# A change to a kernel

A Trainium2 kernel in raw Bass for eight cores. Each change is traced through the code before it is run; then its result is given, and at the end why.

## The inputs

From the reference program:

~~~python
D_MODEL = 1024
BATCH = 8
SEQ = 2048
DEPTH = 2
N_MIXERS = 4
GROUP_WIDTH = D_MODEL // N_MIXERS
D_MIX = N_MIXERS * GROUP_WIDTH
CONV_WIDTH = 31
POOL_WINDOWS = (2, 4, 8, 16)
POOL_GROUP = GROUP_WIDTH // len(POOL_WINDOWS)
SGU_HEADS = 4
SGU_HEAD_DIM = GROUP_WIDTH // SGU_HEADS
SGU_CHUNK = 128
ATT_HEADS = 4
HEAD_DIM = GROUP_WIDTH // ATT_HEADS
KV_DIM = HEAD_DIM
ROPE_DIM = HEAD_DIM // 4
ROPE_THETA = 500000.0
CMP_BLOCK = 32
CMP_STRIDE = 16
SLC_BLOCK = 64
N_SELECT = 8
N_LOCAL = 2
WINDOW = 512
Q_BLOCK = 128
N_BRANCH = 3
D_FF = 4 * D_MODEL
NORM_EPS = 1e-6
NEG_INF = -1e30
FORCE_SCORE = 1e9
IN_WIDTHS = (GROUP_WIDTH, GROUP_WIDTH, GROUP_WIDTH, GROUP_WIDTH, GROUP_WIDTH, ATT_HEADS * HEAD_DIM, KV_DIM, KV_DIM, KV_DIM, KV_DIM, KV_DIM, KV_DIM, ATT_HEADS * N_BRANCH)
D_IN = 5 * GROUP_WIDTH + ATT_HEADS * HEAD_DIM + 6 * KV_DIM + ATT_HEADS * N_BRANCH
def setup_inputs(seed: int = 0) -> dict:
    key = jax.random.key(seed)
    keys = iter(jax.random.split(key, 32))
    f32 = jnp.float32
    L = DEPTH
    def nrm(shape, scale):
        return jax.random.normal(next(keys), shape, f32) * scale
    def gain(shape):
        return 1.0 + nrm(shape, 0.05)
    x = jax.random.normal(next(keys), (BATCH, SEQ, D_MODEL), f32)
    positions = jnp.arange(SEQ, dtype=jnp.int32)[None, :] + jax.random.randint(next(keys), (BATCH, 1), 0, 4096, dtype=jnp.int32)
    return {
        'x': x,
        'positions': positions,
        'pre_mix_norm': gain((L, D_MODEL)),
        'post_mix_norm': gain((L, D_MODEL)),
        'pre_ffn_norm': gain((L, D_MODEL)),
        'post_ffn_norm': gain((L, D_MODEL)),
        'w_in': nrm((L, D_MODEL, D_IN), D_MODEL ** -0.5),
        'conv_w': nrm((L, CONV_WIDTH, GROUP_WIDTH), CONV_WIDTH ** -0.5),
        'conv_b': nrm((L, GROUP_WIDTH), 0.02),
        'conv_ln_g': gain((L, GROUP_WIDTH)),
        'conv_ln_b': nrm((L, GROUP_WIDTH), 0.02),
        'pool_w': nrm((L, len(POOL_WINDOWS), POOL_GROUP, POOL_GROUP), POOL_GROUP ** -0.5),
        'pool_scale': 1.0 + nrm((L, GROUP_WIDTH), 0.1),
        'sgu_ln_g': gain((L, GROUP_WIDTH)),
        'sgu_ln_b': nrm((L, GROUP_WIDTH), 0.02),
        'sgu_w': nrm((L, SGU_HEADS, SGU_CHUNK, SGU_CHUNK), SGU_CHUNK ** -0.5),
        'sgu_b': 1.0 + nrm((L, SGU_HEADS, SGU_CHUNK), 0.05),
        'cmp_k_pe': nrm((L, CMP_BLOCK, KV_DIM), 0.1),
        'cmp_k_w1': nrm((L, CMP_BLOCK * KV_DIM, KV_DIM), (CMP_BLOCK * KV_DIM) ** -0.5),
        'cmp_k_w2': nrm((L, KV_DIM, KV_DIM), KV_DIM ** -0.5),
        'cmp_v_pe': nrm((L, CMP_BLOCK, KV_DIM), 0.1),
        'cmp_v_w1': nrm((L, CMP_BLOCK * KV_DIM, KV_DIM), (CMP_BLOCK * KV_DIM) ** -0.5),
        'cmp_v_w2': nrm((L, KV_DIM, KV_DIM), KV_DIM ** -0.5),
        'w_out': nrm((L, D_MIX, D_MODEL), D_MIX ** -0.5),
        'ffn_w1': nrm((L, D_MODEL, D_FF), D_MODEL ** -0.5),
        'ffn_w2': nrm((L, D_FF, D_MODEL), D_FF ** -0.5),
    }
~~~

## The kernel

This version passes the check below. Parts that the changes do not touch are left out, as marked.

~~~python
import math
import numpy as np
from contextlib import ExitStack
import concourse.bass as bass
import concourse.mybir as mybir
from concourse.bass_utils import run_bass_kernel_spmd
F32 = mybir.dt.float32
BF16 = mybir.dt.bfloat16
I32 = mybir.dt.int32
AF = mybir.ActivationFunctionType
ALU = mybir.AluOpType
AX = mybir.AxisListType
S = 2048
D = 1024
NG = 4
DIN = 1932
DFF = 4096
L = 2
NU = L * NG
# ... lines 20 to 24 left out
class Signal:
# ... lines 26 to 30 left out
    def inc(self, *event):
        self.count += self.by
        self.values[event] = self.count
        return self.sem, self.by
    def at(self, *event):
        return self.sem, self.values.get(event, self.by)
    def last(self):
        return self.sem, self.count
# ... lines 39 to 42 left out
    def wait_ge(self, sem, value):
        if self.seen.get(id(sem), 0) < value:
            self.seen[id(sem)] = value
            self.engine.wait_ge(sem, value)
def merged(*threads):
    heads = [[next(t), t] for t in threads]
    while heads:
        head = min(heads, key=lambda h: h[0])
        try:
            head[0] = next(head[1])
        except StopIteration:
            heads.remove(head)
# ... lines 55 to 83 left out
PARAM_SHAPES = {
    "p_cols": [128, L * 18], "post": [L, 2, D], "chan": [L, 1280],
    "w_a": [L, 2, 128, 4 * 384], "w_b": [L, 2, 128, 4 * 396], "w_feat": [L, 5, 128, 2048],
    "conv_pk": [L, 128, 4096], "pool_wd": [L, 128, 256], "sgu_wT": [L, 128, 512], "sgu_b": [L, 512],
    "cmp_pe": [128, L, 32], "cmp_w1": [L, 128, 2048], "cmp_w2": [128, L, 64],
    "w_out": [L, 4, 128, 2048], "ffn_w1": [L, 16, 128, 2048], "ffn_w2": [L, 16, 128, 2048],
# ... lines 90 to 97 left out
NWS = 7
# ... lines 99 to 114 left out
FIRST = [sum(len(STEPS[v % NG]) for v in range(u)) for u in range(NU + 1)]
# ... lines 116 to 140 left out
def mixer_plan(u):
# ... lines 142 to 150 left out
    for n in range(ns + LAG):
# ... lines 152 to 156 left out
        if 0 < u < NU - 1 and n - 1 in N1_SQ or u and n == CONV_AT[2]:
# ... lines 158 to 173 left out
MIX = [mixer_plan(u) for u in range(NU)]
FFN = Plan([(None, 4.0)] + [(("w1", n), 1.73) for n in range(32)] + [(("w2", n), 0.865) for n in range(64)])
# ... lines 176 to 181 left out
            return t0 + (t1 - t0) * (p - p0) / (p1 - p0)
def mt(u, name, k, after=0):
    p = MIX[u].end[name, k] if after else MIX[u].begin[name, k]
    return (joined(p) if u == 1 else u - 0.12 + p) + 1e-4 * after
def nt(u, k, after=0):
    return mt(u - 1, "s", k, after)
def ft(v, name, k, after=0):
    b, e = (v + 1 if v else 0.88), v + 2
    return b + (e - b) * FFN.end[name, k] + 1e-4 * after if after else b + (e - b) * FFN.begin[name, k]
def xt(v, k):
    return v + 2.055 + 0.02 * k if v < NU - 1 else ft(v, "w2", 60 + k, 3)
def fp(v, name, k, share):
    return ft(v, name, k) + share * (ft(v, name, k, 1) - ft(v, name, k))
def build_program(tables):
    nc = bass.Bass("TRN2", target_bir_lowering=False, dynamic_dma_scratch_size=4096)
    def din(name, shape, dt=F32):
        return nc.dram_tensor(name, list(shape), dt, kind="ExternalInput").ap()
    x_d = din("x", [S, D])
    pos_d = din("positions", [128, 17], I32)
    P = {n: din(n, s) for n, s in PARAM_SHAPES.items()}
    C = {n: din(n, s) for n, s in CONST_SHAPES.items()}
# ... lines 203 to 208 stand in the diff
        def signal(name, by=1):
            return Signal(st.enter_context(nc.semaphore(name)), tables.setdefault(name, {}), by)
        def dma_signal(name):
            return signal(name, 16)
        ps = st.enter_context(nc.psum_tensor("ps", [128, 8, 512], F32))
        psb = ps[:].rearrange("p b n -> p (b n)").bitcast(BF16).rearrange("p (b n) -> p b n", b=8)
        xm = sb("xm", [128, 4, D])
        xf = sb("xf", [128, 4, D])
        hT = sb("hT", [128, 8, 512], BF16)
        hT2 = sb("hT2", [128, 8, 512], BF16)
        hn = sb("hn", [128, 4, D], BF16)
        fT = sb("fT", [128, 32, 512], BF16)
        ws = sb("ws", [128, NWS, 2048], BF16)
        wm = sb("wm", [128, NWM, 2048], BF16)
        yb = sb("yb", [128, 4, 512])
        wpk = sb("wpk", [128, 8, 8, 64], BF16)
        RG = sb("RG", [128, 8 * 270], BF16)
        gT = sb("gT", [128, 2, 544], BF16)
        kslc = sb("kslc", [128, S], BF16)
        kwin = sb("kwin", [128, S], BF16)
        vaug = sb("vaug", [128, 16, 2, 65], BF16)
# ... lines 230 to 247 left out
        peT = sb("peT", [128, L, 32], BF16)
        w2kv = sb("w2kv", [128, L, 64], BF16)
        cols = sb("cols", [128, L, 18])
# ... lines 251 to 294 left out
            return tmpA[:, k // 2, 256 * (k % 2):256 * (k % 2) + 256]
        def ffn_in(u):
            return (hT[:].rearrange("p c t -> p (c t)") if u else fTflat[:, 24 * 512:32 * 512]).rearrange("p (i d) -> p i d", i=4)
        def head_bank(u):
            return 4 if u == 1 else 0
        def conv_bank(u):
            return 0 if u else 4
        otmp = RG[:, 1024:2048].bitcast(F32).rearrange("p (h t d) -> p h t d", h=2, t=4)
        y2 = fT[:, 20:28, :].rearrange("p n t -> p (n t)").bitcast(F32).rearrange("p (i c) -> p i c", i=4)
        r2 = fT[:, 28:32, :].rearrange("p n t -> p (n t)").bitcast(F32).rearrange("p (i c) -> p i c", i=2)
        cosT, sinT, nsinT = trig[:, 0], trig[:, 1], trig[:, 2]
        invwin, invcnt = invp[:, 0:2], invp[:, 2:34].rearrange("p (c t) -> p c t", c=2)
        sgub = kwin[96:97, 0:512]
        sgub4 = sgub.rearrange("p (h t) -> p h t", h=4)
        const_in = dma_signal("const_in")
        pos_in = dma_signal("pos_in")
        ident_in = dma_signal("ident_in")
        mask_in = dma_signal("mask_in")
        param_in = dma_signal("param_in")
        wpk_in = dma_signal("wpk_in")
        bc_in = dma_signal("bc_in")
        post_in = [dma_signal(f"post_in{n}") for n in range(2)]
# ... lines 317 to 322 stand in the diff
        x2_out = [dma_signal(f"x2_out{n}") for n in range(4)]
        gcopy = [dma_signal(f"gcopy{ch}") for ch in range(2)]
        gcopy_p = [dma_signal(f"gcopy_p{ch}") for ch in range(2)]
        gcopy_a = [dma_signal(f"gcopy_a{ch}") for ch in range(2)]
        pe_hn = signal("pe_hn")
        pe_tok = signal("pe_tok")
        pe_feat = signal("pe_feat")
        pe_qk = signal("pe_qk")
        pe_cmp = signal("pe_cmp")
        pe_cq = signal("pe_cq")
        pe_cp = signal("pe_cp")
        pe_conv = signal("pe_conv")
        pe_ct = signal("pe_ct")
        pe_pool = signal("pe_pool")
        pe_sgu = signal("pe_sgu")
        pe_sel = signal("pe_sel")
        pe_s = signal("pe_s")
        pe_pv = signal("pe_pv")
        pe_ot = signal("pe_ot")
        pe_out = signal("pe_out")
        pe_w1 = signal("pe_w1")
        pe_w2 = signal("pe_w2")
# ... lines 345 to 391 left out
        def second(v):
            if v < NU - 1:
                return [divmod(n, 4) for n in range(64)]
            return [divmod(n, 4) for n in range(36)] + [(j, ti) for ti in range(4) for j in range(9, 16)]
        T, A, V, G_ = nc.tensor, nc.scalar, nc.vector, nc.gpsimd
        def rows(u, i):
            t0 = (4 * (u % NG) + i) * 128
            return slice(t0, t0 + 128)
        def early(u, k):
            return u == 0 and k >= 4
        def turn(u, k):
            return NPIECE * u + k - (10 if u else 0)
        def piece(u, k):
            if early(u, k):
                return fTflat[:, 2048 * ((k - 4) % 6):2048 * ((k - 4) % 6 + 1)]
            return wm[:, turn(u, k) % NWM, :]
        def piece_in(u, k):
            return fm_in[(k - 4) % 6] if early(u, k) else wm_in[turn(u, k) % NWM]
        def user(u, k):
            if early(u, k):
                return (0, k - 6) if k >= 10 else None
            n = turn(u, k) - NWM
# ... lines 414 to 419 stand in the diff
        def wait_copy(q, u, ch):
            q.wait_ge(*dve_feat.at(u, 2 * ch + 1))
            if u:
                q.wait_ge(*pe_conv.at(u - 1, 1))
                q.wait_ge(*pe_ot.at(u - 1))
        def sync_program():
            q = Queue(nc.sync)
            dma = nc.sync.dma_start
            def load_x(u, i, what):
                if what == "n1":
                    if u == 1:
                        q.wait_ge(*dve_hn.at(0, "mix", i))
                    elif u:
                        q.wait_ge(*x1_out[i].at(u - 2))
                        q.wait_ge(*dve_hn.at(u - 2, "ffn", i))
                elif u < NU - 1:
                    q.wait_ge(*dve_hn.at(u + 1, "mix", i))
                else:
                    q.wait_ge(*x1_out[i].at(u - 1))
                if u >= NG:
                    q.wait_ge(*x2_out[i].at(u - NG))
                src = x_d if u < NG else x2_d
                dma(out=xm[:, i, :], in_=src[rows(u, i), :]).then_inc(*xm_in[i].inc(what, u))
            def mixer():
                yield -1.0
                dma(out=posi[:], in_=pos_d).then_inc(*pos_in.inc())
# ... lines 446 to 450 left out
                for u in range(NU):
                    g = u % NG
                    for ch in range(2):
                        yield mt(u, "feat", 2 * ch + 1, 3)
                        wait_copy(q, u, ch)
                        for s in range(4):
                            for b in range(2):
                                dma(out=G[32 * s:32 * s + 32, 4 * ch + b, :], in_=gP[32 * b:32 * b + 32, ch, s % 2, s // 2:s // 2 + 270]).then_inc(*gcopy[ch].inc(u))
                    if u == 0:
                        dma(out=bc[:].rearrange("p a c -> p (a c)"), in_=P["chan"][0].partition_broadcast(128)).then_inc(*bc_in.inc(0))
                    if 0 < u < NU - 1:
# ... lines 462 to 464 left out
                    if u == 0:
                        yield mt(u, "s", 0)
                        for w in range(2):
                            dma(out=gpost[:, w, :], in_=P["post"][0, w].partition_broadcast(128)).then_inc(*post_in[w].inc(0))
                    if u == NG - 1:
# ... lines 470 to 472 left out
                        dma(out=bc[:].rearrange("p a c -> p (a c)"), in_=P["chan"][1].partition_broadcast(128)).then_inc(*bc_in.inc(1))
# ... lines 474 to 476 left out
                    if u:
                        yield from tail(u)
                    if u == NG - 1:
                        dma(out=gpost[:, 0, :], in_=P["post"][1, 0].partition_broadcast(128)).then_inc(*post_in[0].inc(1))
            def tail(u):
                for i in range(4):
                    yield mt(u, "out", 2 * i + 1, 6)
                    q.wait_ge(*dve_x.at(u, i))
                    dma(out=x1_d[u // NG, rows(u, i), :], in_=xm[:, i, :]).then_inc(*x1_out[i].inc(u))
            def feed():
                for v in range(NU):
                    for i in range(4):
                        yield ft(v, "w2", 8 + 4 * i)
                        if v:
                            q.wait_ge(*x2_out[i].at(v - 1))
                        q.wait_ge(*x1_out[i].at(v))
                        dma(out=xf[:, i, :], in_=x1_d[v // NG, rows(v, i), :]).then_inc(*xf_in[i].inc(v))
            def finish():
                for v in range(NU):
                    for i in range(4):
                        yield xt(v, i) + 1e-3
                        q.wait_ge(*dve_x2.at(v, i))
                        dst = x2_d if v < NG else out_d
# ... lines 500 to 506 stand in the diff
        def pool_program():
            q = Queue(nc.gpsimd)
            dma = nc.gpsimd.dma_start
            def load_wm(u, k):
                l = u // NG
                if user(u, k) is not None:
                    uu, kk = user(u, k)
                    name, j = PIECES[kk]
                    if name in ("A1", "A", "B1", "B"):
                        q.wait_ge(*pe_tok.at(uu, name, j))
                    elif name == "feat":
                        q.wait_ge(*pe_feat.at(uu, j))
                    elif name == "hid":
                        q.wait_ge(*pe_cmp.at(uu, "hid"))
                    else:
                        q.wait_ge(*pe_out.at(uu, j))
                slot = piece(u, k)
                if k < 2:
                    t = dma(out=slot[:, 0:1536], in_=P["w_a"][l, k])
                elif k < 4:
                    t = dma(out=slot[:, 0:1584], in_=P["w_b"][l, k - 2])
                elif k < 8:
                    t = dma(out=slot, in_=P["w_feat"][l, k - 4])
                elif k < 9:
                    t = dma(out=slot[:, 0:1024], in_=P["w_feat"][l, 4, :, 0:1024])
                elif k < 10:
                    t = dma(out=slot, in_=P["cmp_w1"][l])
                else:
                    t = dma(out=slot, in_=P["w_out"][l, k - 10])
                t.then_inc(*piece_in(u, k).inc(u, k))
            def wm_time(u, k):
# ... lines 538 to 543 left out
                uu, kk = user(u, k)
                return mt(uu, *PIECES[kk], 1)
            def layer(l):
                dma(out=wpk[:].rearrange("p g a m -> p (g a m)"), in_=P["conv_pk"][l]).then_inc(*wpk_in.inc())
                dma(out=poolw[:].rearrange("p c m -> p (c m)"), in_=P["pool_wd"][l]).then_inc(*wpk_in.inc())
                dma(out=sguwT[:].rearrange("p h t -> p (h t)"), in_=P["sgu_wT"][l]).then_inc(*wpk_in.inc())
                dma(out=sgub, in_=P["sgu_b"][l:l + 1]).then_inc(*wpk_in.inc(l))
# ... lines 551 to 554 left out
            def newton(x, y, t, name, steps=(0, 1, 2)):
                for k in steps:
                    if k:
                        q.wait_ge(*pool_step.last())
                    G_.tensor_tensor(t, y, y, op=ALU.mult).then_inc(*pool_step.inc())
                    q.wait_ge(*pool_step.last())
                    G_.tensor_tensor(t, t, x, op=ALU.mult).then_inc(*pool_step.inc())
                    q.wait_ge(*pool_step.last())
                    G_.tensor_scalar(t, t, -0.5, 1.5, op0=ALU.mult, op1=ALU.add).then_inc(*pool_step.inc())
                    q.wait_ge(*pool_step.last())
                    G_.tensor_tensor(y, y, t, op=ALU.mult).then_inc(*(pool_step.inc() if k < 2 else pool_ln.inc(*name)))
            def mixer():
                yield -1.0
                dma(out=identb[:], in_=C["c_ident"]).then_inc(*ident_in.inc())
                q.wait_ge(*xm_in[0].at("n1", 0))
                for k in range(NWM):
                    load_wm(0, k)
                for k in range(4, 10):
                    load_wm(0, k)
                q.wait_ge(*dve_const.at("zeros"))
                dma(out=kslc[64:96, :], in_=C["c_ebig"]).then_inc(*mask_in.inc())
                dma(out=vcmp[:, 64:97], in_=C["c_overlap"]).then_inc(*mask_in.inc())
                dma(out=tri[:].rearrange("p a t -> p (a t)"), in_=C["c_tri"]).then_inc(*mask_in.inc())
                dma(out=selB[:].rearrange("p i j -> p (i j)"), in_=C["c_sel"]).then_inc(*mask_in.inc("all"))
                dma(out=peT[:].rearrange("p l k -> p (l k)"), in_=P["cmp_pe"].rearrange("p l k -> p (l k)")).then_inc(*param_in.inc())
                dma(out=w2kv[:], in_=P["cmp_w2"]).then_inc(*param_in.inc("all"))
                layer(0)
                yield from together(*[work(u) for u in range(NU)])
            def work(u):
# ... lines 584 to 589 left out
                if u < NU - 1:
# ... lines 591 to 595 left out
                for what, k, t in sorted(todo, key=lambda e: e[2]):
# ... lines 597 to 599 left out
                    elif what == "copy":
                        wait_copy(q, u, k)
                        for s in range(4):
                            for b in range(2, 4):
                                dma(out=G[32 * s:32 * s + 32, 4 * k + b, :], in_=gP[32 * b:32 * b + 32, k, s % 2, s // 2:s // 2 + 270]).then_inc(*gcopy_p[k].inc(u))
                    elif what == "wpk":
                        q.wait_ge(*pe_conv.at(u - 1, 1))
                        q.wait_ge(*pe_sgu.at(u - 1, 1))
                        layer(1)
                    elif what == "sguw":
                        mask_gating(k)
                    elif what == "v":
                        q.wait_ge(*dve_bn.at(u, "v"))
                        newton(bns[:, :, 7], nv[:, 0], nv[:, 1], (u, "v"))
                    elif what == "conv":
                        q.wait_ge(*dve_conv.at(u, "seed"))
                        newton(bnc[:, :, 7], nc_[:, 0], nc_[:, 1], (u, "conv"))
                    elif what == "n1":
                        q.wait_ge(*dve_bn.at(u + 1, "n1"))
                        newton(ssm[:, 0, :], nx[:, 0], nx[:, 1], (u + 1, "n1"))
                    else:
                        pt = PT[0:32 * g + 32, k, :]
                        q.wait_ge(*act_pc.at(u, k))
# ... lines 623 to 641 stand in the diff
                for v in range(NU - 1):
                    yield ft(v, "w2", 63, 6)
                    q.wait_ge(*dve_bn.at(v, "f"))
                    newton(nf[:, 2], nf[:, 0], nf[:, 1], (v, "f"))
            merged(mixer(), feed(), finish())
        def pe_program():
            q = Queue(nc.tensor)
            def wait_wm(u, k):
                q.wait_ge(*piece_in(u, k).at(u, k))
            def head(u):
                l, g = divmod(u, NG)
                b0 = head_bank(u)
                qr = rotated(u)[1]
                for i in range(4):
                    yield mt(u, "hT", i)
                    if u == 0:
                        q.wait_ge(*ident_in.at())
                    elif u == 1:
                        q.wait_ge(*act_pool.at(0, 1))
                        q.wait_ge(*dve_sgu.at(0, 1))
                    else:
                        q.wait_ge(*dve_hT.at(u - 1, "ffn"))
# ... lines 664 to 718 left out
            def compress(u):
                l, g = divmod(u, NG)
# ... lines 721 to 750 left out
                t.then_inc(*pe_cmp.inc(u, "w2"))
# ... lines 752 to 770 left out
            def convolve(u):
                l, g = divmod(u, NG)
# ... lines 773 to 815 left out
            def attend(u):
                l, g = divmod(u, NG)
# ... lines 818 to 837 left out
                def values(n):
# ... lines 839 to 847 left out
                    last = n + 2 >= len(steps) or steps[n + 2][0:2] != (br, hp)
                    for qt in range(qlo, qhi + 1):
                        c0 = (qt - 4 * g) * 65
                        t = T.matmul(ps[:, 2 + h % 2, c0:c0 + 65], lhsT=PT[:, N % NPT, (qt - qlo) * 128:(qt - qlo + 1) * 128],
                                     rhs=vaug[:, kt, br, :], start=(first and qt == qlo), stop=(last and qt == qhi))
# ... lines 853 to 861 left out
            def tail(u):
                l, g = divmod(u, NG)
# ... lines 864 to 878 left out
                for n in range(8):
                    yield mt(u, "out", n)
                    i, dh = divmod(n, 2)
# ... lines 882 to 900 left out
                    t.then_inc(*pe_hn.inc(u, "ffn", i))
            def mixer():
                for u in range(NU):
                    if u != 1:
                        yield from head(u)
                    if u:
                        yield from compress(u)
                        yield from convolve(u)
                        yield from attend(u)
                        yield from tail(u)
                    else:
                        yield from together(compress(u), convolve(u), attend(u))
            def feed():
                for v in range(NU):
                    for n in range(32):
                        yield ft(v, "w1", n)
                        q.wait_ge(*dve_hT.at(v, "ffn"))
                        q.wait_ge(*act_hT.at(v, "ffn"))
                        if n >= 4:
                            q.wait_ge(*act_relu.at(v, n - 4))
                        elif v:
                            q.wait_ge(*act_y.at(v - 1, 1, n))
                        else:
                            q.wait_ge(*act_feat.at(1, 4 + n if n else 8))
                        slot = (32 * v + n // 2) % NWS
                        q.wait_ge(*ws_in[slot].at(v, n // 2))
                        for c in range(8):
                            if c in (2, 4, 6):
                                yield fp(v, "w1", n, c / 8)
                            w = ws[:, slot, c * 256 + (n % 2) * 128:c * 256 + (n % 2 + 1) * 128]
                            t = T.matmul(ps[:, 4 + n % 4, :], lhsT=w, rhs=hT2[:, c, :], start=(c == 0), stop=(c == 7))
                        t.then_inc(*pe_w1.inc(v, n))
                    for place, (j, ti) in enumerate(second(v)):
                        yield ft(v, "w2", place)
                        n = 4 * j + ti
                        dh, s8 = divmod(j, 8)
                        slot = (32 * v + 16 + j) % NWS
                        q.wait_ge(*ws_in[slot].at(v, 16 + j))
                        q.wait_ge(*dve_f.at(v, 4 * s8 + 3))
                        if s8 == 0:
                            if dh:
                                q.wait_ge(*act_y.at(v, 0, ti))
                            else:
                                q.wait_ge(*act_relu.at(v, 28 + ti))
                        for c in range(4):
                            if c == 2:
                                yield fp(v, "w2", place, 0.5)
                            t = T.matmul(ps[:, 4 + ti, :], lhsT=fT[:, s8 * 4 + c, ti * 128:(ti + 1) * 128], rhs=ws[:, slot, c * 512:(c + 1) * 512],
                                         start=(s8 == 0 and c == 0), stop=(s8 == 7 and c == 3))
                        t.then_inc(*pe_w2.inc(v, n))
            merged(mixer(), tail(0), head(1), feed())
        def act_program():
            q = Queue(nc.scalar)
            def std(u, which, i):
                w = ("mix", "y", "ffn").index(which)
                q.wait_ge(*act_ss.at(u, which, i))
                A.activation(out=stm[:, w, i:i + 1], in_=ssm[:, w, i:i + 1], func=AF.Sqrt, bias=epsb[:, 0:1]).then_inc(*act_std.inc(u, which, i))
            def squares(u, i):
                if u > 1:
                    q.wait_ge(*pe_hn.at(u - 1, "mix", i))
                    q.wait_ge(*dve_vtok.at(u - 1, 3))
                    q.wait_ge(*pool_ln.at(u - 1, "n1"))
                elif u:
# ... lines 964 to 969 left out
            def head(u):
                l, g = divmod(u, NG)
# ... lines 972 to 1034 left out
            def compress(u):
                l, g = divmod(u, NG)
# ... lines 1037 to 1063 left out
            def convolve(u):
                l, g = divmod(u, NG)
# ... lines 1066 to 1070 left out
            def attend(u):
                l, g = divmod(u, NG)
                for n, (br, hp, h, kt, qlo, qhi) in enumerate(STEPS[g]):
                    N = FIRST[u] + n
                    ncol = (qhi - qlo + 1) * 128
                    if 0 < u < NU - 1 and n in N1_SQ:
# ... lines 1077 to 1089 left out
            def tail(u):
                l, g = divmod(u, NG)
# ... lines 1092 to 1118 left out
                if u:
                    q.wait_ge(*pe_w1.at(u - 1, 31))
# ... lines 1121 to 1123 left out
            def mixer():
                yield -0.9
                A.dma_start(out=cols[:].rearrange("p l c -> p (l c)"), in_=P["p_cols"]).then_inc(*const_in.inc())
                A.dma_start(out=invp[:], in_=C["c_invpool"]).then_inc(*const_in.inc("all"))
                q.wait_ge(*dve_const.at("zeros"))
                A.activation(out=stf[:, 0:1], in_=epsb[:, 0:1], func=AF.Sqrt)
                for i in range(4):
                    squares(0, i)
                    std(0, "mix", i)
                q.wait_ge(*dve_ang.at("ang"))
                A.activation(out=trig[:, 0:2].rearrange("p a i j -> p (a i j)"), in_=tmpA[:, 0, 0:272], func=AF.Sin).then_inc(*act_sin.inc())
                for u in range(NU):
                    if u != 1:
                        yield from head(u)
                    if u:
                        yield from compress(u)
                        yield from convolve(u)
                        yield from attend(u)
                        yield from tail(u)
                    else:
                        yield from together(compress(u), convolve(u), attend(u))
# ... lines 1145 to 1149 left out
            def feed():
                for v in range(NU):
                    for n in range(32):
                        yield ft(v, "w1", n, 1)
                        q.wait_ge(*pe_w1.at(v, n))
                        if v and n < 8:
                            q.wait_ge(*(dve_f.at(v, n - 2) if n > 1 else pe_w2.at(v - 1, 63)))
                        elif n >= 4:
                            q.wait_ge(*dve_f.at(v, n - 4))
                            if v and n < 12:
                                q.wait_ge(*dve_x2.at(v - 1, n - 8))
                        A.activation(out=relu_out(v, n), in_=ps[:, 4 + n % 4, :], func=AF.Relu).then_inc(*act_relu.inc(v, n))
                    for dh in range(2):
                        for ti in range(4):
                            n = 32 * dh + 28 + ti
                            yield ft(v, "w2", n, 1)
                            q.wait_ge(*pe_w2.at(v, n))
                            if dh == 0:
                                q.wait_ge(*dve_f.at(v, 28 + ti))
                                A.copy(yb[:, ti, :], ps[:, 4 + ti, :])
                            elif v < NU - 1:
                                A.copy(y2[:, ti, :], ps[:, 4 + ti, :])
                            q.wait_ge(*act_y.last())
                            if dh == 0 and v:
                                q.wait_ge(*dve_bn.at(v - 1, "f"))
                            A.activation(out=ps[:, 4 + ti, :] if dh == 0 or v < NU - 1 else hT[:, ti, :], in_=ps[:, 4 + ti, :], func=AF.Square, scale=1.0 / 32, accum_out=ssf[:, ti, dh:dh + 1]).then_inc(*act_y.inc(v, dh, ti))
                            if dh and v == NU - 1:
                                q.wait_ge(*act_y.at(v, 1, ti))
                                A.activation(out=stf[:, ti:ti + 1], in_=ssf[:, ti, 0:1], func=AF.Identity, bias=ssf[:, ti, 1:2]).then_inc(*act_sy.inc(v, ti, 0))
                                q.wait_ge(*act_sy.at(v, ti, 0))
                                A.activation(out=stf[:, ti:ti + 1], in_=stf[:, ti:ti + 1], func=AF.Sqrt, bias=epsb[:, 0:1]).then_inc(*act_sy.inc(v, ti, 1))
            merged(mixer(), tail(0), head(1), feed())
        def dve_program():
# ... lines 1183 to 1185 left out
            def after():
                q.wait_ge(*dve_step.last())
# ... lines 1188 to 1255 left out
            def norm_ahead(u, n):
                scale = N1_SCALE if u else (3, 4, 5, 6)
                if u < NU - 1:
# ... lines 1259 to 1264 left out
            def values_norm(u):
                l, g = divmod(u, NG)
# ... lines 1267 to 1278 left out
            def pooling(u, ch):
                l, g = divmod(u, NG)
# ... lines 1281 to 1315 left out
            def head(u):
                l, g = divmod(u, NG)
# ... lines 1318 to 1408 left out
            def compress(u):
                l, g = divmod(u, NG)
                r0 = 32 * g
                yield mt(u, "cw2", 0, 1)
                q.wait_ge(*pe_cmp.at(u, "w2"))
# ... lines 1414 to 1471 left out
            def convolve(u):
                l, g = divmod(u, NG)
# ... lines 1474 to 1511 left out
            def attend(u):
                l, g = divmod(u, NG)
# ... lines 1514 to 1532 left out
                def head_out(br, hp):
# ... lines 1534 to 1540 left out
                    if (br, hp) != (1, 0):
                        q.wait_ge(*dve_oacc.last())
# ... lines 1543 to 1558 left out
            def tail(u):
                l, g = divmod(u, NG)
                yield mt(u, "ot", 0, 1)
                q.wait_ge(*pe_ot.at(u))
                V.tensor_copy(nsaT[:], psb[:, 0, :].rearrange("p (c t) -> p c t", c=2)).then_inc(*dve_nT.inc(u))
                def residual(i):
                    norm(u, "y", i)
                    q.wait_ge(*post_in[0].at(l))
                    q.wait_ge(*xm_in[i].at("res", u))
                    y = ps[:, 2 * (i % 2):2 * (i % 2) + 2, :]
                    step(V.scalar_tensor_tensor(y, y, rsm[:, 1, i:i + 1], gpost[:, 0, :].rearrange("p (a d) -> p a d", a=2), op0=ALU.mult, op1=ALU.mult))
                    after()
                    x = xm[:, i, :].rearrange("p (a d) -> p a d", a=2)
                    V.tensor_tensor(x, y, x, op=ALU.add).then_inc(*dve_x.inc(u, i))
                def ffn_norm(i):
                    norm(u, "ffn", i)
                    V.tensor_scalar(ffn_in(u)[:, i, :], xm[:, i, :], rsm[:, 2, i:i + 1], None, op0=ALU.mult).then_inc(*dve_hn.inc(u, "ffn", i))
                for i in range(4):
                    yield mt(u, "out", 2 * i + 1, 3)
                    residual(i)
                    if i:
                        yield mt(u, "out", 2 * i + 1, 4)
                        ffn_norm(i - 1)
                yield mt(u, "out", 7, 7)
                ffn_norm(3)
                yield mt(u, "hT2", 3, 1)
                q.wait_ge(*pe_hn.at(u, "ffn", 3))
                if u:
                    q.wait_ge(*pe_w1.at(u - 1, 31))
                for c in (0, 1, 4, 5):
                    t = V.tensor_scalar(hT2[:, c, :], psb[:, c // 2, (c % 2) * 512:(c % 2 + 1) * 512], cols[:, l, 8 + c:9 + c], None, op0=ALU.mult)
                t.then_inc(*dve_hT.inc(u, "ffn"))
            def mixer():
                yield -1.0
                start()
                for i in range(4):
                    norm(0, "mix", i)
                    V.tensor_scalar(hn[:, i, :], xm[:, i, :], rsm[:, 0, i:i + 1], None, op0=ALU.mult).then_inc(*dve_hn.inc(0, "mix", i))
                q.wait_ge(*const_in.at("all"))
                for u in range(NU):
                    if u != 1:
                        yield from head(u)
                    if u:
                        yield from compress(u)
                        yield from convolve(u)
                        yield from attend(u)
                        yield from tail(u)
                    else:
                        yield from together(compress(u), convolve(u), attend(u))
            def feed():
                for v in range(NU):
                    for n in range(32):
                        yield ft(v, "w1", n, 2)
                        q.wait_ge(*act_relu.at(v, n))
                        if v:
                            q.wait_ge(*pe_w2.at(v - 1, 63))
                        else:
                            q.wait_ge(*pe_hn.at(0, "ffn", 3))
                            q.wait_ge(*pe_qk.at(1, 2))
                        if v and n == 20:
                            q.wait_ge(*dve_x2.at(v - 1, 3))
                        r = relu_out(v, n)
                        V.tensor_tensor(fT[:, n, :], r, r, op=ALU.mult).then_inc(*dve_f.inc(v, n))
            def finish():
                def fstep(t):
                    return t.then_inc(*dve_fstep.inc())
                def fafter():
                    q.wait_ge(*dve_fstep.last())
                for v in range(NU):
                    last = v == NU - 1
                    if not last:
                        yield ft(v, "w2", 63, 5)
                        q.wait_ge(*act_y.at(v, 1, 3))
                        if v:
                            q.wait_ge(*dve_x2.at(v - 1, 3))
                        step(V.scalar_tensor_tensor(nf[:, 2], ssf[:, :, 0], EPS, ssf[:, :, 1], op0=ALU.add, op1=ALU.add))
                        after()
                        guess(nf[:, 2], nf[:, 0]).then_inc(*dve_bn.inc(v, "f"))
                    for ti in range(4):
                        yield xt(v, ti)
                        if last:
                            q.wait_ge(*act_sy.at(v, ti, 1))
                            fstep(V.reciprocal(rsf[:, ti:ti + 1], stf[:, ti:ti + 1]))
                            fafter()
                            rs, hi = rsf[:, ti:ti + 1], ps[:, 4 + ti, :]
                        else:
                            q.wait_ge(*pool_ln.at(v, "f"))
                            rs, hi = nf[:, 0, ti:ti + 1], y2[:, ti, :]
                        q.wait_ge(*post_in[1].at(v // NG))
                        q.wait_ge(*xf_in[ti].at(v))
                        V.scalar_tensor_tensor(hi, hi, rs, gpost[:, 1, 512:1024], op0=ALU.mult, op1=ALU.mult)
                        fstep(V.scalar_tensor_tensor(yb[:, ti, :], yb[:, ti, :], rs, gpost[:, 1, 0:512], op0=ALU.mult, op1=ALU.mult))
                        fafter()
                        V.tensor_tensor(xf[:, ti, 512:1024], hi, xf[:, ti, 512:1024], op=ALU.add)
                        V.tensor_tensor(xf[:, ti, 0:512], yb[:, ti, :], xf[:, ti, 0:512], op=ALU.add).then_inc(*dve_x2.inc(v, ti))
            merged(mixer(), tail(0), head(1), feed(), finish())
# ... lines 1655 to 1660 left out
def laid_out(inputs):
    w = {n: np.asarray(v, dtype=np.float32) for n, v in inputs.items()}
    o = {}
    def by_partition(v, n):
        return v.reshape(L, n, 128).transpose(0, 2, 1)
    o["p_cols"] = np.concatenate([by_partition(w["pre_mix_norm"], 8), by_partition(w["pre_ffn_norm"], 8), by_partition(w["pool_scale"], 2)],
                                 axis=2).transpose(1, 0, 2).reshape(128, L * 18)
    o["post"] = np.stack([w["post_mix_norm"], w["post_ffn_norm"]], axis=1)
    o["chan"] = np.concatenate([w[n] for n in ("sgu_ln_g", "sgu_ln_b", "conv_b", "conv_ln_g", "conv_ln_b")], axis=1)
    w_in = w["w_in"].reshape(L, 2, 4, 128, DIN).transpose(0, 1, 3, 2, 4)
    o["w_a"] = np.concatenate([w_in[..., 1280:1536], w_in[..., 1664:1728], w_in[..., 1792:1856]], axis=-1).reshape(L, 2, 128, 4 * 384)
    o["w_b"] = np.concatenate([w_in[..., 1024:1280], w_in[..., 1728:1792], w_in[..., 1856:1920], w_in[..., 1920:1932]], axis=-1).reshape(L, 2, 128, 4 * 396)
    f = w["w_in"].reshape(L, 8, 128, DIN).transpose(0, 2, 1, 3)
    feat = np.zeros((L, 10, 128, 1024), np.float32)
    for n, c in enumerate(FEAT_COLS):
        feat[:, n] = f[..., c:c + 128].reshape(L, 128, 1024)
    o["w_feat"] = feat.reshape(L, 5, 2, 128, 1024).transpose(0, 1, 3, 2, 4).reshape(L, 5, 128, 2048)
    pk = np.zeros((L, 4, 32, 8, 8, 2, 32), np.float32)
    for m in range(32):
        for late in range(2):
            taps = np.zeros((L, 32, 8), np.float32)
            taps[:, late:late + 31] = w["conv_w"].reshape(L, 31, 8, 32)[..., m]
            pk[:, :, m, :, :, late, m] = taps.reshape(L, 8, 4, 8).transpose(0, 2, 3, 1)
    o["conv_pk"] = pk.reshape(L, 128, 4096)
    pw = np.zeros((2, 64, L, 2, 2, 64), np.float32)
    for gi in range(4):
        pw[gi % 2, :, :, gi // 2, gi % 2, :] = w["pool_w"][:, gi].transpose(1, 0, 2)
    o["pool_wd"] = pw.reshape(128, L, 256).transpose(1, 0, 2)
    o["sgu_wT"] = w["sgu_w"].transpose(0, 3, 1, 2)
    o["sgu_b"] = w["sgu_b"].reshape(L, 512)
    o["cmp_pe"] = np.concatenate([w[n].transpose(2, 0, 1) for n in ("cmp_k_pe", "cmp_v_pe")], axis=0)
    o["cmp_w1"] = np.concatenate([w[n].reshape(L, 32, 64, 64).transpose(0, 2, 1, 3) for n in ("cmp_k_w1", "cmp_v_w1")], axis=1).reshape(L, 128, 2048)
    o["cmp_w2"] = np.concatenate([w["cmp_k_w2"], w["cmp_v_w2"]], axis=1).transpose(1, 0, 2)
    o["w_out"] = w["w_out"].reshape(L, 2, 4, 128, 2, 512).transpose(0, 4, 1, 3, 2, 5).reshape(L, 4, 128, 2048)
    o["ffn_w1"] = w["ffn_w1"].reshape(L, 8, 128, 16, 256).transpose(0, 3, 2, 1, 4).reshape(L, 16, 128, 2048)
    o["ffn_w2"] = w["ffn_w2"].reshape(L, 8, 4, 128, 2, 512).transpose(0, 4, 1, 3, 2, 5).reshape(L, 16, 128, 2048)
# ... lines 1697 to 1719 left out
~~~

## The check

Each version is built for the chip and then run in the instruction-level simulator with its race detector on. The run must end, and the outputs must be finite and agree with the reference within bounds. A version can fail by a data race, a semaphore race, a deadlock, NaN or inf, wrong values, a read of memory that it has not written, or a refusal by the build. The simulator fills memory that was never written with NaN and refuses most reads of bytes that still belong to an earlier tile.

## Change 1, to the kernel above

~~~diff
--- before.py
+++ after.py
@@ -203,6 +203,7 @@
     out_d = nc.dram_tensor("out", [S, D], F32, kind="ExternalOutput").ap()
     x1_d = nc.dram_tensor("x1_d", [L, S, D], F32, kind="Internal").ap()
     x2_d = nc.dram_tensor("x2_d", [S, D], F32, kind="Internal").ap()
+    wb_d = nc.dram_tensor("wb_d", [L, 32, 128, 2048], BF16, kind="Internal").ap()
     with ExitStack() as st:
         def sb(name, shape, dt=F32):
             return st.enter_context(nc.sbuf_tensor(name, list(shape), dt))
@@ -317,6 +318,7 @@
         wm_in = [dma_signal(f"wm_in{n}") for n in range(NWM)]
         fm_in = [dma_signal(f"fm_in{n}") for n in range(6)]
         ws_in = [dma_signal(f"ws_in{n}") for n in range(NWS)]
+        wb_out = [dma_signal(f"wb_out{n}") for n in range(NWS)]
         xm_in = [dma_signal(f"xm_in{n}") for n in range(4)]
         xf_in = [dma_signal(f"xf_in{n}") for n in range(4)]
         x1_out = [dma_signal(f"x1_out{n}") for n in range(4)]
@@ -414,6 +416,17 @@
             if n < 0:
                 return None
             return (0, n) if n < NWM else divmod(n + 10, NPIECE)
+        def free_time(v, k):
+            vv, kk = divmod(32 * v + k - NWS, 32)
+            return ft(vv, "w1", 2 * kk + 1, 1) if kk < 16 else ft(vv, "w2", 4 * (kk - 16) + 3, 1)
+        def wait_free(q, v, k):
+            vv, kk = divmod(32 * v + k - NWS, 32)
+            if kk < 16:
+                q.wait_ge(*pe_w1.at(vv, 2 * kk + 1))
+            else:
+                q.wait_ge(*pe_w2.at(vv, 4 * (kk - 16) + 3))
+            if vv % NG == 0:
+                q.wait_ge(*wb_out[(32 * vv + kk) % NWS].at(vv, kk))
         def wait_shifted(q, u, ch):
             q.wait_ge(*gcopy[ch].at(u))
             q.wait_ge(*(gcopy_p if u else gcopy_a)[ch].at(u))
@@ -500,7 +513,22 @@
                         dma(out=dst[rows(v, i), :], in_=xf[:, i, :]).then_inc(*x2_out[i].inc(v))
                     if v == NG - 1:
                         dma(out=gpost[:, 1, :], in_=P["post"][1, 1].partition_broadcast(128)).then_inc(*post_in[1].inc(1))
-            merged(mixer(), tail(0), feed(), finish())
+            def weights():
+                for v in range(NU):
+                    for k in range(32):
+                        slot = (32 * v + k) % NWS
+                        if v % NG:
+                            yield free_time(v, k)
+                            wait_free(q, v, k)
+                            q.wait_ge(*wb_out[(32 * (v - v % NG) + k) % NWS].at(v - v % NG, k))
+                            dma(out=ws[:, slot, :], in_=wb_d[v // NG, k]).then_inc(*ws_in[slot].inc(v, k))
+                        else:
+                            yield ft(v, "w1", 2 * k, 1) if k < 16 else ft(v, "w2", 4 * (k - 16), 1)
+                            q.wait_ge(*ws_in[slot].at(v, k))
+                            dma(out=wb_d[v // NG, k], in_=ws[:, slot, :]).then_inc(*wb_out[slot].inc(v, k))
+            merged(mixer(), tail(0), feed(), finish(), weights())
+            for n in range(NWS):
+                q.wait_ge(*wb_out[n].last())
             for n in range(4):
                 q.wait_ge(*x2_out[n].last())
                 q.wait_ge(*x1_out[n].last())
@@ -623,19 +651,14 @@
                         G_.affine_select(out=pt, in_=pt, pattern=[[1, 512]], compare_op=ALU.is_ge, fill=0.0,
                                          base=g * 512 - 15, channel_multiplier=-16).then_inc(*pool_pc.inc(u, k))
             def feed():
-                for v in range(NU):
+                for v in (0, NG):
                     for k in range(32):
                         n = 32 * v + k
                         if n < NWS:
                             yield 0.45 if n < 3 else mt(1, "B", 3, 5)
                         else:
-                            vv, kk = divmod(n - NWS, 32)
-                            if kk < 16:
-                                yield ft(vv, "w1", 2 * kk + 1, 1)
-                                q.wait_ge(*pe_w1.at(vv, 2 * kk + 1))
-                            else:
-                                yield ft(vv, "w2", 4 * (kk - 16) + 3, 1)
-                                q.wait_ge(*pe_w2.at(vv, 4 * (kk - 16) + 3))
+                            yield free_time(v, k)
+                            wait_free(q, v, k)
                         src = P["ffn_w1"][v // NG, k] if k < 16 else P["ffn_w2"][v // NG, k - 16]
                         dma(out=ws[:, n % NWS, :], in_=src).then_inc(*ws_in[n % NWS].inc(v, k))
             def finish():
~~~

### Trace

1. The diff, hunk by hunk.
   - Hunk 1: a DRAM tensor `wb_d`, [2, 32, 128, 2048] BF16, Internal.
   - Hunk 2: seven DMA signals `wb_out0..6`.
   - Hunk 3: `free_time` and `wait_free`. They use `pe_w1` and `pe_w2`, plus `wb_out` when the slot's previous user belongs to unit 0 or 4.
   - Hunk 4: a sync thread `weights()`. For v = 0, 4 it stores `ws` slots to `wb_d`; for the other v it loads `ws` from `wb_d` and increments `ws_in[slot]`. Final waits on `wb_out` are added.
   - Hunk 5: the pool `feed()` loops over v in (0, 4) only, with the waits moved into `wait_free`. It still increments `ws_in`.

2. `wb_d` operands. `wb_d[v // NG, k]` is [128, 2048] BF16 and `ws[:, slot, :]` is [128, 2048] BF16. Both are equal in dtype, so the sync queue carries no cast; the Trainium skill's DMA page ties casts to GpSimd. The F32 to BF16 load of `P["ffn_w1"]` stays on `nc.gpsimd`. The indices v // NG are 0 and 1, and k is 0..31. The size is 2·32·128·2048·2 bytes = 32 MiB of DRAM, and SBUF does not grow. Closed.

3. Is `wb_d` written before it is read? For v = 1, k = 0 the load waits `wb_out[(32*0 + 0) % 7].at(0, 0)`. The store of (0, 0) incremented `wb_out[0]` under exactly that event. For v = 7, k = 31, v - v % NG = 4 and the index is (128 + 31) % 7 = 5, the slot used by the store of (4, 31). All `wb_out` increments come from one thread in one program, so their values rise in trace order. Closed by `q.wait_ge(*wb_out[...].at(v - v % NG, k))`.

4. Can a slot be overwritten while the store still reads it? Fill n = 7 is (0, 7): divmod(0, 32) = (0, 0), so it waits `pe_w1.at(0, 1)` and `wb_out[0].at(0, 0)`. Fill n = 35 is (1, 3): divmod(28, 32) = (0, 28), so it waits `pe_w2.at(0, 51)` and `wb_out[0].at(0, 28)`. Fill n = 42 is (1, 10): divmod(35, 32) = (1, 3), so it waits `pe_w1.at(1, 7)` with no store to await. The last, n = 255, has previous user 248 = (7, 24), giving `pe_w2.at(7, 35)`. In `second(7)` the first 36 places are in plain order, so that event exists and lies late enough. Data lifetimes close.

5. Who increments `ws_in`, and which numbers do the waits use? `Signal.inc` reads `self.count += self.by` and `self.values[event] = self.count`. The value of an event is therefore its place in the order in which the Python code is traced, over the whole `Signal` object. Before the change only the pool `feed()` called `ws_in[...].inc`, in n order, so trace order matched the order at run time. After the change two programs call it: `pool_program` for n = 0..31 and 128..159, and `sync_program` for n = 32..127 and 160..255.

6. Do the two traces interleave? Each program ends in its own `merged(...)`, which drains its threads before it returns: sync in `merged(mixer(), tail(0), feed(), finish(), weights())`, pool in `merged(mixer(), feed(), finish())`. Nothing in `merged` passes control to another program. The `yield` times thus order events only inside one program. All increments of one program for a slot come before all of the other's. The calls of the programs are in left-out lines, so both orders are taken. `Signal`'s constructor is left out as well; the printed `inc` has a plain running count.

7. Slot 0, sync traced first. Multiples of 7 in 0..255 number 37. Pool owns 0, 7, 14, 21, 28, 133, 140, 147, 154, which is 9; sync owns 28. Sync's events take 16 up to 448. Pool's (0, 0) then takes 464.
   - At run time the first fill is pool's n = 0, which raises `ws_in0` to 16.
   - PE waits `ws_in[0].at(0, 0)`, which is 464, before the first `w1` matmul.
   - Sync waits the same 464 before storing (0, 0).
   - Pool's n = 7 waits `pe_w1.at(0, 1)`, which PE cannot give, and `wb_out[0].at(0, 0)`, which sync cannot give.
   
   Nothing else increments `ws_in0`: sync's first load for that slot is n = 35, behind the stalled store in its own queue. PE, sync and pool stand still for ever.

8. Slot 0, pool traced first. Pool's n = 0..28 take 16..80, correct, and its 133..154 take 96..144. Sync's n = 35 takes 160. Unit 0's recorded counts are right. For unit 1 the fill n = 35 would make the count 96, but PE's wait at `ws_in[slot].at(v, n // 2)` for (1, 3) asks for 160. The next fill of the slot, n = 42, waits `pe_w1.at(1, 7)`, which lies behind that very wait on PE. Pool's n = 133 waits for unit 3's use of n = 126. The wait for 160 cannot be met, and this order cannot pass either. Slot 4 meets it even earlier: pool owns 4, 11, 18, 25 and 130, 137, 144, 151, 158, nine values up to 144, so n = 32 is recorded as 160 where 80 is reached.

9. Could `tables` correct this? `tables.setdefault(name, {})` keeps event values by name, and `at` looks them up so that a program traced early can wait on an event traced later. It stores the same `self.count` numbers. A second build with the same program order gives 464 (or 160) again. `Queue.wait_ge` drops a wait only where `seen` already reached the value, and for these first waits it did not.

10. Do the other signals share this trait? Copies of one kind on three queues use three signals, `gcopy`, `gcopy_p` and `gcopy_a`. `post_in`, `xm_in`, `x1_out` and `x2_out` are incremented by sync in the printed lines. `ws_in` is the one here whose increments are split over two programs.

11. Could a race come before the stall? The fills of one slot are ordered through PE completion and the stores, so two increments of one `ws_in` are not in flight together. The inflated values make waits later, not earlier, up to the stall in both orders. In the pool-first case the too-low value 96 for n = 133 would be met early, but the PE queue never gets past unit 1.

12. The riskiest addition is sync's `ws_in[slot].inc(v, k)` beside pool's. The recorded values follow program trace order while the semaphore follows run-time order, and both possible orders hold a wait that no remaining increment can satisfy. This holds on every schedule. The data hand-offs through `wb_d` and the slots are otherwise sound. The forecast is a deadlock: PE stops on a `ws_in` wait at the first feed-forward weights, or at unit 1, with sync and pool behind it. The remaining doubt is the left-out lines around `Signal` and the program calls.

Verdict before the run: it deadlocks (chance of passing: 10 in 100).

### Result

The version deadlocked.

~~~text
DeadlockException: Deadlock detected!
simulate(): machine quiescent with 5 timeline(s) still parked — deadlock:
  Core 0: PL waits for PE, PE waits for PL.
  Core 0: PL is stuck at I-1280 (EventSemaphore, just before kernel.py:663): pe_w1 (Sem171) is 0 and must be >= 2. PE I-3574 (Matmult, kernel.py:954) would add 1, but comes 11 instructions after I-3563, where PE is stuck; 255 more instructions would add to it.
  Core 0: PE is stuck at I-3563 (EventSemaphore, just before kernel.py:954): ws_in0 (Sem119) is 16 and must be >= 464. PL I-1282 (DMACopy, kernel.py:663) would add 16, but comes 2 instructions after I-1280, where PL is stuck; 35 more instructions would add to it.
  Core 0: SP is stuck at I-113 (EventSemaphore, just before kernel.py:528): ws_in0 (Sem119) is 16 and must be >= 464. PL I-1282 (DMACopy, kernel.py:663) would add 16, but comes 2 instructions after I-1280, where PL is stuck; 35 more instructions would add to it. What other engines have yet to add would bring it only to 144, and what SP would add comes after this wait.
  Core 0: DVE is stuck at I-19166 (EventSemaphore, just before kernel.py:1440): pe_cmp (Sem159) is 5 and must be >= 6. PE I-3570 (Matmult, kernel.py:773) would add 1, but comes 7 instructions after I-3563, where PE is stuck; 20 more instructions would add to it.
  Core 0: ACT is stuck at I-15426 (EventSemaphore, just before kernel.py:1184): pe_w1 (Sem171) is 0 and must be >= 1. PE I-3574 (Matmult, kernel.py:954) would add 1, but comes 11 instructions after I-3563, where PE is stuck; 255 more instructions would add to it.
~~~

## Trying a fix

Step 7 found this fault: PE at I-3563 and SP at I-113 await ws_in0 at 464, 28 sync increments plus one pool increment, while it holds 16. Separate signals for each issuing program make recorded counts match; only PE's two weight waits must choose by unit.

~~~diff
--- before.py
+++ after.py
@@ -320,4 +320,5 @@
         ws_in = [dma_signal(f"ws_in{n}") for n in range(NWS)]
         wb_out = [dma_signal(f"wb_out{n}") for n in range(NWS)]
+        wb_in = [dma_signal(f"wb_in{n}") for n in range(NWS)]
         xm_in = [dma_signal(f"xm_in{n}") for n in range(4)]
         xf_in = [dma_signal(f"xf_in{n}") for n in range(4)]
@@ -522,5 +523,5 @@
                             wait_free(q, v, k)
                             q.wait_ge(*wb_out[(32 * (v - v % NG) + k) % NWS].at(v - v % NG, k))
-                            dma(out=ws[:, slot, :], in_=wb_d[v // NG, k]).then_inc(*ws_in[slot].inc(v, k))
+                            dma(out=ws[:, slot, :], in_=wb_d[v // NG, k]).then_inc(*wb_in[slot].inc(v, k))
                         else:
                             yield ft(v, "w1", 2 * k, 1) if k < 16 else ft(v, "w2", 4 * (k - 16), 1)
@@ -947,5 +948,5 @@
                             q.wait_ge(*act_feat.at(1, 4 + n if n else 8))
                         slot = (32 * v + n // 2) % NWS
-                        q.wait_ge(*ws_in[slot].at(v, n // 2))
+                        q.wait_ge(*(wb_in if v % NG else ws_in)[slot].at(v, n // 2))
                         for c in range(8):
                             if c in (2, 4, 6):
@@ -959,5 +960,5 @@
                         dh, s8 = divmod(j, 8)
                         slot = (32 * v + 16 + j) % NWS
-                        q.wait_ge(*ws_in[slot].at(v, 16 + j))
+                        q.wait_ge(*(wb_in if v % NG else ws_in)[slot].at(v, 16 + j))
                         q.wait_ge(*dve_f.at(v, 4 * s8 + 3))
                         if s8 == 0:
~~~

Pool alone now increments ws_in and sync alone wb_in, each in fill order, so PE and the stores wait for reachable counts. Slot reuse stays ordered through PE and wb_out. Seven more semaphores are needed; the printed numbers suggest room below 256. A cycle that the first stall hid, with sync's other waits ahead of a weight load, remains possible, but the printed times put each load before its use. Chance of passing: 84 in 100.

The patched version passed the check.

The run confirms that separate signals let the simulated program end within the check's bounds; the patched version was not run on a chip. It cures the fault and adds no ordering, keeping the whole change at the price of seven more semaphores. The forecast's room below 256 was a guess, since some signals stand in left-out lines.

## Why change 1 failed

The rule comes from the printed `inc`: for the values that it records to be right, one signal's increments must be traced in the order in which they run. Before change 1, pool's `feed()` alone incremented `ws_in`, in fill order, and that protected every wait on it. A chip would hang too (not run), because the wait values are part of the program. The Trainium skill's page on debugging hangs lists unsatisfiable semaphore waits as a cause.

The trace in hindsight. The forecast was right. Step 5 found that values are assigned in tracing order, and step 7 decided the case by counting slot 0's fills and following the first one. Both hold, and the message repeats step 7's numbers. Recounted: 37 = 9 + 28 for slot 0; for slot 4, with pool traced first, nine pool fills end at 144, so n = 32 gets 160 where 80 is reached.

The order of the program calls and `Signal`'s constructor were left out, and steps 6 to 9 said so or took both cases. The result settles the order as sync first and agrees with a plain running count. Step 8's pool-first case was not run. The patched version keeps the `wb_d` and slot hand-offs that steps 3 and 4 closed, and it passed with them.

To carry over. When a change moves some increments of a semaphore to another engine's program, and wait values come from a count kept during tracing, compare tracing order with run order on each such semaphore. Where they differ, give each program its own signal.
